# A change to a kernel

A Trainium2 kernel in raw Bass. Each change is traced through the code before it is run; then its result is given, and at the end why.

## The inputs

From the reference program:

~~~python
D_MODEL = 1024
BATCH = 1
SEQ = 1024
DEPTH = 1
DEC_BATCH = 8
DEC_SEQ = 1
PAST_LEN = 2048
PAGE_SIZE = 128
RW_HEADS = 8
RW_HEAD = 64
RW_WIDTH = RW_HEADS * RW_HEAD
DECAY_LORA = 64
AAA_LORA = 64
GATE_LORA = 128
RW_COLS = 3 * RW_WIDTH + DECAY_LORA + AAA_LORA + GATE_LORA
RW_GN_EPS = 1e-5 * RW_HEAD * RW_HEAD
DA_HEADS = 4
DA_QK = 64
DA_V = 2 * DA_QK
DA_QK_WIDTH = 2 * DA_HEADS * DA_QK
DA_V_WIDTH = DA_HEADS * DA_V
DA_COLS = 2 * DA_QK_WIDTH + DA_V_WIDTH
GATE_COLS = 2 * D_MODEL
IN_COLS = RW_COLS + DA_COLS + GATE_COLS
D_FF = 128 * ((8 * D_MODEL // 3 + 127) // 128)
ROPE_THETA = 10000.0
Q_BLOCK = 128
NORM_EPS = 1e-6
F32 = jnp.float32
kernel_name = "rwkv7_diffattn_macaron_hybrid_step"
~~~

The reference program's inputs, by name, type and shape:

~~~text
x_prompt: float32 [1, 1024, 1024]
x_sample: float32 [8, 1, 1024]
cache_k: float32 [1, 160, 128, 8, 64]
cache_v: float32 [1, 160, 128, 4, 128]
state_wkv: float32 [1, 8, 8, 64, 64]
state_shift: float32 [1, 8, 1792]
page_table: int32 [8, 16]
ffn1_norm: float32 [1, 1024]
ffn1_up: float32 [1, 1024, 5632]
ffn1_down: float32 [1, 2816, 1024]
mix_norm: float32 [1, 1024]
w_in: float32 [1, 1024, 5376]
gate_bias: float32 [1, 2048]
rw_mu: float32 [1, 1792]
rw_w0: float32 [1, 512]
rw_w2: float32 [1, 64, 512]
rw_a0: float32 [1, 512]
rw_a2: float32 [1, 64, 512]
rw_g2: float32 [1, 128, 512]
rw_k_k: float32 [1, 512]
rw_k_a: float32 [1, 512]
rw_r_k: float32 [1, 8, 64]
rw_ln_w: float32 [1, 512]
rw_ln_b: float32 [1, 512]
da_lq1: float32 [1, 64]
da_lk1: float32 [1, 64]
da_lq2: float32 [1, 64]
da_lk2: float32 [1, 64]
da_subln: float32 [1, 512]
w_proj_a: float32 [1, 512, 1024]
w_proj_b: float32 [1, 512, 1024]
w_out: float32 [1, 1024, 1024]
ffn2_norm: float32 [1, 1024]
ffn2_up: float32 [1, 1024, 5632]
ffn2_down: float32 [1, 2816, 1024]
final_norm: float32 [1024]
~~~

## The kernel

This version passes the check below. Parts that the changes do not touch are left out, as marked.

~~~python
import concourse.bass as bass
from concourse import mybir
from concourse.alu_op_type import AluOpType as ALU
from contextlib import ExitStack
import math
import numpy as np
F32 = mybir.dt.float32
F32R = mybir.dt.float32r
I32 = mybir.dt.int32
ACT = mybir.ActivationFunctionType
AX = mybir.AxisListType.X
ds = bass.ds
P = 128
D = 1024
KT = D // P
NP = 1024
NS = 8
NT = NP + NS
NCH = 3
# ... lines 20 to 22 left out
FT = 22
GROUP = 8
RW = 512
RW_COLS = 3 * RW + 256
ZT = RW_COLS // P
HP = 4
QT0, VT0, GT0 = ZT, ZT + 2 * HP, ZT + 3 * HP
GT = 2 * KT
C = 128
NC = NP // C
# ... lines 33 to 39 left out
SCALE = 64 ** -0.5
LOGDECAY = -math.exp(-0.5)
LEVELS = 5
PRODUCTS = [("b11", 0), ("t1", 4), ("t2", 2), ("b21", 0), ("t3", 2), ("t4", 6), ("b22", 4)]
NPROD = len(PRODUCTS)
# ... lines 45 to 49 left out
BEGIN = (CONV, 0)
PRODUCTS_OF = tuple(NPROD * (FT - b) for b in BEGIN)
# ... lines 52 to 73 left out
CONST_AT = {}
# ... lines 75 to 78 left out
def shape_constants():
# ... lines 80 to 102 left out
    inv = (np.float32(10000.0) ** (-np.arange(32, dtype=np.float32) / np.float32(32))).astype(np.float32)
# ... lines 104 to 112 left out
SIDE = sorted([(1, 3, "rows", 0, 0), (1, 4, "rows", 1, 0), (2, 1, "self", 0, 0), (15, 3, "z_rows", 0, 0)]
# ... lines 114 to 116 left out
NSIDE = len(SIDE)
# ... lines 118 to 120 left out
LINES = [
    [("x_loaded0", 16), ("a11_in_one", 16 * (FT - CONV)), ("k_back", 16), ("a11_in", 16 * FT)], [("x_loaded1", 16), ("a12_in_one", 16 * (FT - CONV)), ("q_back", 16), ("a12_in", 16 * FT)],
    [("x_loaded2", 16), ("a21_in_one", 16 * (FT - CONV)), ("cum_back0", 16), ("a21_in", 16 * FT)],
    [("x_loaded3", 16), ("a22_in_one", 16 * (FT - CONV)), ("cum_back1", 16), ("a22_in", 16 * FT)], [("x_loaded4", 16), ("state_loaded", 16 * NS)],
    [("x_loaded5", 16), ("g2_loaded", 16)], [("x_loaded6", 16), ("gd_back", 16)], [("x_loaded7", 16), ("lora_loaded", 32)],
    [("g_stored0_one", 32 * 6), ("x_saved", 16 * KT), ("gate_saved0", 8 * GT), ("g_stored0", 16 * FT)],
    [("params_loaded2", 16 * len(PARAMS)), ("g_stored1_one", 32 * 6), ("gate_saved1", 8 * GT), ("g_stored1", 16 * FT)],
    [("g_stored2_one", 32 * 6), ("rotary_loaded", 16), ("v_stored", 32), ("g_stored2", 16 * FT)], [("x_spilled0_one", 16), ("q_saved", 16 * HP), ("kk_back", 16 * HP), ("x_spilled0", 64)],
    [("x_spilled1_one", 16), ("k_saved", 16 * HP), ("b_back", 16 * HP), ("x_spilled1", 64)], [("x_in0_one", 16), ("k_stored0", 16 * HP), ("kp_back", 16 * HP), ("x_in0", 16)],
    [("x_in1_one", 16), ("k_stored1", 16 * HP), ("r_back", 16 * HP), ("x_in1", 16)], [("p_in_one", 64), ("row_stored", 32), ("v_back", 16 * HP), ("p_in", 64)],
# ... lines 131 to 144 stand in the diff
    [("ps_read_one", 6 * (FT - CONV)), ("q_diag", NS), ("ck_akr", NC), ("ps_read", 6 * FT)],
    [("gate_ready_one", FT - CONV), ("wsam_made", HP), ("ck_arb", NC), ("gate_ready", 2 * FT)],
# ... lines 147 to 158 stand in the diff
    [("s_max_all", 1), ("ck_kt", NC), ("b11_ready", 4), ("t2_ready", 2)],
]
PRIMED = {
# ... lines 162 to 164 left out
class Events(dict):
    def __init__(self, nc, ctx):
        super().__init__()
        self.nc, self.ctx, self.base = nc, ctx, {}
        for line in LINES:
            shared, total = self.make(line[0][0]), 0
# ... lines 171 to 183 left out
    def at(self, name, n):
        return self[name], n + self.base.get(name, 0)
def build(nc, A):
    ctx = ExitStack()
    with ctx:
        ev = Events(nc, ctx)
# ... lines 190 to 192 left out
        def at(name, cols, offset=None, dt=F32):
            if offset is None:
                offset = place[0]
                place[0] = (place[0] + cols * 4 + 31) // 32 * 32
            return nc.alloc_sbuf_tensor_at(name, [P, cols], dt, offset=offset)
# ... lines 198 to 204 left out
        def cols(name, first, n):
            return at(name, n, arena + first * TILE)[:, :]
        T = at("tmp", 2 * NT)[:, :].rearrange("p (s n) -> p s n", n=NT)
        rstd = at("rstd", NT)[:, :]
        rmix = at("rstd_mix", NT)[:, :]
# ... lines 210 to 216 left out
        small = at("small", 64)[:, :]
# ... lines 218 to 228 left out
        def K(name, n=None):
            width = n or dict(CONST_COLS)[name]
            first = CONST_AT[name]
            if first >= CONST_AT[LOOP_CONSTS]:
                first -= CONST_AT[LOOP_CONSTS]
                return masks[:, first:first + width]
            return const[:, first:first + width]
# ... lines 236 to 245 left out
        Q = tiles("q_rot", 0, HP)
        Kr = tiles("k_rot", 4, HP)
        rot = tiles("rotary", 28, 2)
        Vtok = cols("v_tok", 24, 8 * 512).rearrange("p (t n) -> p t n", n=512)
        kst = [cols(f"k_out{s}", 39, 1024)[:, 512 * s:512 * s + 512].rearrange("p (t n) -> p t n", n=P) for s in range(2)]
        srows = cols("sample_rows", 36, 1024)
        kring = cols("key_ring", 30, 8 * 512).rearrange("p (g j n) -> p g j n", g=2, j=4)
        prod = cols("kq_prod", 28, 4 * 512)
        SC = cols("score_sums", 34, 1024)
        lw2 = cols("lora_w2a2", 35, 1024)[:, 0:512]
        Qdg = cols("q_diag", 35, 1024)[:, 512:1024]
# ... lines 257 to 259 left out
        fac = tiles("factor", 36, 1)[:, 0, :]
        ring = tiles("z_ring", 37, 2)
# ... lines 262 to 268 stand in the diff
        Wp = cols("s_weights", 35, 512)
        sm = rstd[:, 0:512]
        osum = rstd[:, 512:1024]
        smax, ssum, sexp = sm[:, 0:64], sm[:, 128:192], sm[:, 192:256]
        wself = sm[:, 256:288]
        qrow = [rstd[:, 512 * s:512 * s + 512] for s in range(2)]
        smaxp, vw = sm[:, 352:416], sm[:, 416:420]
# ... lines 276 to 359 left out
        PS = ctx.enter_context(nc.psum_tensor("ps", [P, 8, 512], F32))
        PSf = PS[:, :, :].rearrange("p a n -> p (a n)")
# ... lines 362 to 364 left out
        def ps4(bank, first=0, n=64):
# ... lines 366 to 428 left out
        def bc(a, n):
            return a.broadcast_to([a.shape[0], a.shape[1], n])
# ... lines 431 to 434 left out
        def over_both(a):
            return a.unsqueeze(1).unsqueeze(1).broadcast_to([a.shape[0], 2, HP, a.shape[1]])
        def heads8(a):
            return a.rearrange("p x h n -> p (x h) n")
        halves = (slice(0, 64), slice(64, 128))
# ... lines 440 to 442 left out
        def settle(eng):
            if eng is nc.scalar:
                nc.scalar.activation(idle[:, 0:1], idle[:, 1:2], ACT.Copy)
# ... lines 446 to 453 stand in the diff
            return PS[:, bank, :].rearrange("p (x h n) -> p x h n", x=2, h=HP)
        def two_banks(bank, first):
            return PS[:, bank:bank + 2, first:first + HP * 64].rearrange("p x (h n) -> p x h n", h=HP)
        T1_PS, DX_PS, DY_PS, U_PS = [by_head(b) for b in (0, 1, 2, 7)]
        R_PS, LO_PS, L_PS, ABA_PS = [two_banks(b, n) for b, n in ((3, 0), (3, 256), (5, 0), (5, 256))]
        AKA_PS, AKR_PS, ABR_PS = [PS[:, b:b + 2, :].rearrange("p x (h n) -> p x h n", h=HP) for b in (5, 3, 5)]
# ... lines 460 to 472 stand in the diff
        @block.sync
        def _(sp):
# ... lines 475 to 484 left out
            def quarter(m, name, slot, j, s, k):
                up = wsrc[("ffn1_up", "ffn2_up")[m]]
                sp.dma_start(slot, up[:, k:k + 4, (j + s * FT) * P:(j + s * FT + 1) * P]).then_inc(ev[of(m, name)], 16)
            def block_loads(m):
# ... lines 489 to 495 left out
                for j in range(j0 + 1, FT):
                    done, sums = (j - j0 - 1) * NPROD, (j - j0 - 1) * 4
                    sp.wait_ge(*ev.at(of(m, "op_low"), done + 2))
                    sp.wait_ge(*ev.at(of(m, "sum_made"), sums + 3))
                    quarter(m, "a21_in", A21, j, 1, 0)
                    sp.wait_ge(*ev.at(of(m, "op_low"), done + 3))
                    sp.wait_ge(*ev.at(of(m, "sum_made"), sums + 4))
# ... lines 503 to 508 left out
                for g, (f0, n) in enumerate(GROUPS2):
                    for i in range(KT // 2):
                        for s in range(2):
                            if g == 0 and i == 0:
                                sp.wait_ge(*ev.at(of(m, "op_low"), PRODUCTS_OF[m] - (1 if m == 1 and s == 0 else 0)))
# ... lines 514 to 546 left out
            sp.dma_start(Kr, k_save.rearrange("h p n -> p h n")).then_inc(ev["k_back"], 16)
            sp.dma_start(Q, q_save.rearrange("h p n -> p h n")).then_inc(ev["q_back"], 16)
# ... lines 549 to 558 left out
            sp.wait_ge(*ev.at("scores_done", STEPS))
# ... lines 560 to 596 left out
        def _(pool):
# ... lines 598 to 704 left out
            for half in range(2):
                pool.wait_ge(*ev.at(f"kv_moved{half}", 2 * HP))
                pool.dma_start(A["v_prompt"][0, 0, half * 512:half * 512 + 512].rearrange("(t p) h d -> p t (h d)", p=P),
                               Vtok[:, 4 * half:4 * half + 4, :]).then_inc(ev["v_stored"], 16)
            pool.wait_ge(*ev.at("side_moved", SIDE_AT["rows", 1, 0]))
# ... lines 710 to 720 left out
            for n in range(UNITS):
# ... lines 722 to 729 left out
                if n >= ZT:
                    pool.wait_ge(*ev.at(f"gate_made{s}", p - ZPAIRS + 1))
                    pool.dma_start(g_save[n - ZT], T[:, s, :]).then_inc(ev[f"gate_saved{s}"], 16)
# ... lines 733 to 745 left out
                if n == 16:
                    pool.wait_ge(*ev.at("side_moved", SIDE_AT["z_rows", 0, 0]))
# ... lines 748 to 757 left out
            pool.wait_ge(*ev.at("z_stored0", 16 * ring_before(ZT)))
            pool.wait_ge(*ev.at("z_stored1", 16 * ring_before(ZT + 1)))
# ... lines 760 to 778 left out
            def bonus_products(c):
                cols = slice(c * C, NT if c == NC - 1 else (c + 1) * C)
                if c == NC - 1:
                    pool.wait_ge(*ev.at("rows_saved", 160))
                nc.gpsimd.tensor_tensor(Kf[:, :, cols], Rf[:, :, cols], Kf[:, :, cols], ALU.mult).then_inc(ev["ck_rk"], 1)
# ... lines 784 to 798 left out
                mask(c, 1)
            for done in ("kk_back", "b_back", "kp_back", "r_back"):
# ... lines 801 to 807 stand in the diff
            queries(0)
            first_masks(0)
# ... lines 810 to 829 left out
            for j in range(NCH):
                b = third_of(j)
                pool.wait_ge(*ev.at("y_used", NCH + j + 1))
                nc.gpsimd.tensor_tensor(CUM[:, :, b], CUM[:, :, b], ybonus[:, :, b], ALU.add).then_inc(ev["y_added"], 1)
            pool.wait_ge(*ev.at("ya_split", NCH))
# ... lines 835 to 845 left out
            pool.wait_ge(*ev.at("yb_split", NCH))
# ... lines 847 to 867 left out
            pool.wait_ge(*ev.at("product_done", last + 1))
            pool.dma_start(X2[:, 0:4, :], x_save[0:4].rearrange("k p n -> p k n")).then_inc(ev["x_in0"], 16)
            pool.wait_ge(*ev.at("product_done", last + 2))
# ... lines 871 to 873 left out
            pool.wait_ge(*ev.at("product_done", last + 7))
# ... lines 875 to 879 left out
        def _(act):
# ... lines 881 to 1049 left out
            for u in range(3 * HP):
# ... lines 1051 to 1053 left out
                if u == 3:
                    act.wait_ge(*ev.at("lam_sums", 1))
                    sc.activation(small[:, 0:2], PS[:, 7, 0:2], ACT.Exp).then_inc(ev["lam_exp"], 1)
                if u > HP:
                    move_rows(u - HP - 1)
            def side_move(i, k, kind, a, j):
                act.wait_ge(*ev.at("side_made", i + 1))
                src, third = PS[:, 6 + i % 2, :], slice(j * CH, (j + 1) * CH)
                if kind == "rows":
                    sc.activation(srows[0:NS, 512 * a:512 * a + 512], src[0:NS], ACT.Copy).then_inc(ev["side_moved"], 1)
                if kind == "q":
                    if a >= 2:
                        act.wait_ge(*ev.at("k_used1", 2 * (a - 1)))
                    sc.activation(qrow[a % 2], src, ACT.Copy).then_inc(ev["side_moved"], 1)
                if kind == "self":
# ... lines 1069 to 1071 left out
                    last.then_inc(ev["side_moved"], 1)
                if kind == "z_rows":
                    act.wait_ge(*ev.at("z_stored0", 16 * ring_before(ZT)))
                    sc.activation(zrow[0:9 * ZT, :], src[0:9 * ZT, 0:P], ACT.Copy).then_inc(ev["side_moved"], 1)
                if kind == "w":
                    if a and j == 0:
                        act.wait_ge(*ev.at("cum_made", 2 * a))
                    sc.activation(run[:, third], src[:, 0:CH], ACT.Sigmoid, bias=param("rw_w0", a)).then_inc(ev["side_moved"], 1)
                if kind == "a":
                    if a and j == 0:
                        act.wait_ge(*ev.at("prep_stored", 4 * 16 * a))
                    sc.activation(bh[:, third], src[:, 0:CH], ACT.Sigmoid, bias=param("rw_a0", a)).then_inc(ev["side_moved"], 1)
                if kind == "kk":
                    sc.activation(kktok[:, 0:16], src[:, 0:16], ACT.Sqrt)
                    sc.activation(kktok[0:NS, 16:18], src[0:NS, 16:18], ACT.Sqrt).then_inc(ev["side_moved"], 1)
                if kind == "back":
                    now = slice(3 * j * P, 3 * j * P + 3 * P if j < 2 else NT)
                    sc.activation(fac[:, now], src[:, 0:now.stop - now.start], ACT.Copy).then_inc(ev["side_moved"], 1)
            def squares(h):
# ... lines 1091 to 1093 left out
                sc.activation(kkh, kf[:, h, :], ACT.Copy, scale=param("rw_k_k", h)).then_inc(ev["kk_scaled"], 1)
# ... lines 1095 to 1099 left out
                sc.activation(fac, kkh, ACT.Square).then_inc(ev["kk_sq"], 1)
# ... lines 1101 to 1104 left out
            def factors(h):
                act.wait_ge(*ev.at("kk_made", h + 1))
                act.wait_ge(*ev.at("side_moved", SIDE_AT["a", h, 2]))
# ... lines 1108 to 1135 left out
            sc.activation(wsam, wsam, ACT.Exp, scale=LOGDECAY).then_inc(ev["w_sample"], 1)
            sc.activation(span, span, ACT.Exp, scale=LOGDECAY).then_inc(ev["ck_span"], 1)
            def sample_exp():
                act.wait_ge(*ev.at("s_shifted", 2))
# ... lines 1140 to 1156 stand in the diff
                    act.wait_ge(*ev.at("cum_back1", 16))
                for h in range(HP):
                    last = sc.activation(Pb[:, h, :], CUMX[h][:, c, :], ACT.Exp, scale=LOGDECAY)
                last.then_inc(ev["ck_p"], 1)
                for h in range(HP):
                    last = sc.activation(Pinv[:, h, :], CUMX[h][:, c, 1:C + 1], ACT.Exp, scale=-LOGDECAY)
# ... lines 1163 to 1175 stand in the diff
                if step == STEPS - 2:
                    act.wait_ge(*ev.at("cum_back0", 16))
                    act.wait_ge(*ev.at("gate_saved0", 8 * GT))
                    act.wait_ge(*ev.at("gate_saved1", 8 * GT))
# ... lines 1180 to 1191 stand in the diff
                    if FILL_STEP[4 * b + 3] == step:
                        act.wait_ge(*ev.at("value_used", 4 * b + 4))
                        sc.activation(osum, PS[:, 7, :], ACT.Copy).then_inc(ev["osum_moved"], 1)
            def move(c, k, dst):
                act.wait_ge(*ev.at("ck_tok", 3 * c + k + 1))
                sc.activation(dst, TOK_PS[k], ACT.Copy).then_inc(ev["ck_tok_moved"], 1)
# ... lines 1198 to 1200 left out
            def solution(p, half):
                act.wait_ge(*ev.at("ck_u", 2 * p + half + 1))
                q = halves[half]
                sc.activation(heads8(Us)[q], heads8(U_PS)[q], ACT.Copy, scale=-1.0).then_inc(ev["ck_u_moved"], 1)
            act.wait_ge(*ev.at("o_sample", NS))
            sc.activation(osq_sample, Q[:, :, NP:NT], ACT.Square).then_inc(ev["o_sq"], 1)
# ... lines 1207 to 1209 left out
            sc.activation(rmix[:, NP:NT], PS[:, 3, P:P + NS], ACT.Copy, scale=1.0 / P).then_inc(ev["o_rows"], 1)
            for c in range(NC + 1):
# ... lines 1212 to 1214 left out
                if c:
                    act.wait_ge(*ev.at("ck_r", p + 1))
                    sc.activation(Rs, R_PS, ACT.Copy).then_inc(ev["ck_r_moved"], 1)
                    if c == NC:
                        act.wait_ge(*ev.at("y_sample_in", 1))
                        sc.activation(Bf[:, :, NP:NT], CUM[:, :, NP:NT], ACT.Square).then_inc(ev["y_sample_sq"], 1)
                    solution(p, 0)
                if c < NC:
                    t1_move(c, 1)
                    act.wait_ge(*ev.at("ck_lo", c + 1))
                    sc.activation(LO[halves[0]], LO_PS[halves[0]], ACT.Copy).then_inc(ev["ck_lo_moved"], 1)
# ... lines 1226 to 1229 left out
                if c:
                    act.wait_ge(*ev.at("ck_y", p + 1))
                    sc.activation(CUM[:, :, p * C:(p + 1) * C], Y_PS, ACT.Copy)
                    sc.activation(Bf[:, :, p * C:(p + 1) * C], Y_PS, ACT.Square).then_inc(ev["ck_y_out"], 1)
# ... lines 1234 to 1242 left out
            sc.activation(Rf[:, 0, :], Rf[:, 0, :], ACT.Sqrt).then_inc(ev["y_root"], 1)
            act.wait_ge(*ev.at("o_inverse", 2 * HP))
            sc.activation(rmix, rmix, ACT.Sqrt).then_inc(ev["o_root"], 1)
            split(0, AT_MERGE)
            for j in range(NCH):
                b = third_of(j)
                act.wait_ge(*ev.at("y_used", 2 * NCH + j + 1))
                sc.activation(YA[0][:, :, b], CUM[:, :, b], ACT.Copy).then_inc(ev["ya_high"], 1)
# ... lines 1251 to 1264 left out
            def turned_halves(k):
                act.wait_ge(*ev.at("d_made", k + 1))
                sc.activation(X[:, k, :], X[:, k, :], ACT.Copy, scale=norm2(k)).then_inc(ev["x_scaled2"], 1)
                act.wait_ge(*ev.at("x_scaled2", k + 1))
                sc.activation(T1x[:, 0, 0, k, :], X[:, k, 0:HALF], ACT.Copy).then_inc(ev["t1_high"], 1)
            def square(k):
                if k >= 3:
                    act.wait_ge(*ev.at("sq_added", KT - 1 + k - 2))
                sc.activation(T[:, k % 2, :] if k else rstd, X[:, k, :], ACT.Square).then_inc(ev["sq_made"], 1)
            def lower_high(k):
                sc.activation(B2x[:, :, 0, k - 4, :], halved(X[:, k, :]), ACT.Copy, scale=norm2(k)).then_inc(ev["b2_high"], 1)
# ... lines 1276 to 1309 left out
        def _(dve):
            ev.prime(dve, "vector")
            v = nc.vector
            def in_turn(instruction):
                dve.drain()
# ... lines 1315 to 1520 left out
                    in_turn(v.tensor_copy(vsam[:, h, :], T[:, s, NP:NT]).then_inc(ev["vsam_made"], 1))
# ... lines 1522 to 1545 left out
            def decay_sums(h):
# ... lines 1547 to 1550 left out
                    done = v.tensor_tensor_scan(now, K("ones", C if 0 < c < NC else MID), now, 0.0, ALU.mult, ALU.add)
# ... lines 1552 to 1565 left out
                in_turn(v.tensor_tensor(cumx[:, :, 1:MID + 1], r3[:, :, 0:MID], bc(mid, MID), ALU.subtract).then_inc(ev["cum_made"], 1))
            def inverse_norms(h):
                dve.wait_ge(*ev.at("side_moved", SIDE_AT["kk", h, 0]))
                in_turn(v.tensor_scalar(kktok, kktok, 1e-12, None, ALU.max))
                in_turn(v.reciprocal(kktok, kktok).then_inc(ev["norm_inverse"], 1))
            def unit_keys(h):
                dve.wait_ge(*ev.at("side_moved", SIDE_AT["back", h, 2]))
# ... lines 1573 to 1575 left out
            for n in range(UNITS):
# ... lines 1577 to 1582 left out
                in_turn(v.tensor_tensor(ch3(z), dense[s], ch3(rmix), ALU.mult).then_inc(ev[f"psum_free{s}"], 1))
                if n < ZT:
# ... lines 1585 to 1591 left out
                    in_turn(v.tensor_copy(zlast[:, :, m:m + 1], z[:, NP - 1:NT].unsqueeze(2)).then_inc(ev["z_last"], 1))
# ... lines 1593 to 1617 left out
            def sample_softmax(piece):
                if piece == 0:
                    dve.wait_ge(*ev.at("s_max_all", 1))
                    dve.wait_ge(*ev.at("side_moved", SIDE_AT["self", 0, 0]))
                    in_turn(v.tensor_tensor(smax, smax, sself, ALU.max))
                    in_turn(v.tensor_tensor(VIEW_SC, VIEW_SC, pages(smax), ALU.subtract).then_inc(ev["s_shifted"], 1))
                    in_turn(v.tensor_tensor(sself, sself, smax, ALU.subtract).then_inc(ev["s_shifted"], 1))
                if piece == 1:
                    dve.wait_ge(*ev.at("s_exp", 2))
                    in_turn(v.tensor_reduce(smx, SC.rearrange("p (b g m) -> p b m g", b=NS, g=PAGES), AX, ALU.add)\
                        .then_inc(ev["s_sum_part"], 1))
                if piece == 2:
                    dve.wait_ge(*ev.at("s_sum", 1))
                    in_turn(v.tensor_tensor(ssum, sexp, PS[:, 7, 0:64], ALU.add))
                    in_turn(v.memset(PS[:, 7, :], 0.0))
                    in_turn(v.tensor_tensor(strip_sum, K("ident_stack")[:, 0:HP], K("ident_stack")[:, 32:32 + HP], ALU.add))
                    in_turn(v.reciprocal(ssum, ssum))
                    odd = ssum.rearrange("p (n a) -> p a n", a=2)[:, 1]
                    in_turn(v.tensor_scalar(odd, odd, small[:, 3:4], None, ALU.mult))
                    in_turn(v.tensor_tensor(VIEW_SC, VIEW_SC, pages(ssum), ALU.mult))
                    in_turn(v.tensor_tensor(sexp, sexp, ssum, ALU.mult))
                    two = SC.rearrange("p (n a) -> p a n", a=2)
                    in_turn(v.tensor_tensor(Wp, two[:, 0], two[:, 1], ALU.subtract).then_inc(ev["s_weights"], 1))
                    two = sexp.rearrange("p (n a) -> p a n", a=2)
                    in_turn(v.tensor_tensor(wself, two[:, 0], two[:, 1], ALU.subtract).then_inc(ev["s_weights"], 1))
                    dve.wait_ge(*ev.at("s_weights", 2))
            def sample_out(b):
                in_turn(v.tensor_tensor(vw.unsqueeze(2), vsam[:, :, b:b + 1],
                                wself.rearrange("p (b h) -> p h b", b=NS)[:, :, b:b + 1], ALU.mult))
                dve.wait_ge(*ev.at("osum_trans", b + 1))
# ... lines 1648 to 1665 stand in the diff
                dve.wait_ge(*ev.at("o_rows", qi + 1))
                in_turn(v.tensor_scalar(rmix[:, b], rmix[:, b], 0.0, EPS, ALU.max, ALU.add))
# ... lines 1668 to 1694 stand in the diff
            dve.wait_ge(*ev.at("value_used", 4 * NS))
            in_turn(v.memset(Ss[0], 0.0).then_inc(ev["ck_s"], 1))
            dve.wait_ge(*ev.at("ck_span", 1))
            dve.wait_ge(*ev.at("masks_loaded", 16))
            def wide(name):
                return K(name).unsqueeze(1).broadcast_to([P, 2 * HP, C])
            def blocks(c):
                x = heads8(Xs[c % 2])
                dve.wait_ge(*ev.at("ck_blocks", c + 1))
                if c:
                    dve.wait_ge(*ev.at("ck_mask", level(c - 1, LEVELS - 1)))
# ... lines 1706 to 1708 left out
            def level_sums(c, l):
                x, y = heads8(Xs[c % 2]), heads8(Ys[c % 2])
                if l < LEVELS - 1:
                    dve.wait_ge(*ev.at("ck_dx", c * (LEVELS - 1) + l + 1))
# ... lines 1713 to 1721 left out
            def next_state(p):
# ... lines 1723 to 1725 left out
                in_turn(v.tensor_tensor(new, new, bc(span[:, :, p:p + 1], 64), ALU.mult).then_inc(ev["ck_s"], 1))
# ... lines 1727 to 1731 left out
            def centred_values(c):
                dve.wait_ge(*ev.at("ck_tok_moved", 3 * c + 1))
# ... lines 1734 to 1745 left out
            def token_rows(p):
                cols = slice(p * C, NT if p == NC - 1 else (p + 1) * C)
# ... lines 1748 to 1750 left out
                in_turn(v.tensor_copy(Rf[:, 1, cols], PS[:, 7, n:2 * n]).then_inc(ev["ck_rows_in"], 1))
                in_turn(v.reciprocal(Rf[:, 0, cols], Rf[:, 0, cols]).then_inc(ev["y_inverse"], 1))
            ROW_OF = [0, 0, 1, 2, 2, 3, 3, 4, 4]
            def state_step(k):
                h, part = divmod(k, 9)
                S, n = St[:, h], 5 * h + ROW_OF[part]
                row = rowring[:, n % 2].rearrange("p j b -> p b j")
                if part in (0, 2, 3, 5, 7):
                    dve.wait_ge(*ev.at(f"row_back{n % 2}", 32 * (n // 2 + 1)))
                if part == 0:
                    in_turn(v.tensor_tensor(stm, S, row, ALU.mult).then_inc(ev["row_used"], 1))
                if part == 1:
                    in_turn(v.tensor_reduce(sa, stm, AX, ALU.add))
                if part == 2:
                    in_turn(v.tensor_tensor(S, S, row, ALU.mult).then_inc(ev["row_used"], 1))
                if part == 3:
                    in_turn(v.tensor_tensor(stm, sa.unsqueeze(2).broadcast_to([P, NS, 64]), row, ALU.mult).then_inc(ev["row_used"], 1))
# ... lines 1768 to 1774 left out
                if part == 7:
                    in_turn(v.tensor_tensor(stm, S, row, ALU.mult).then_inc(ev["row_used"], 1))
# ... lines 1777 to 1852 left out
            for j in range(NCH):
                b, scale = third_of(j), spread_at(3 * NCH + j)
# ... lines 1855 to 1960 left out
        def _(pe):
# ... lines 1962 to 2124 left out
            def turn_rows(i):
# ... lines 2126 to 2129 left out
                for half in range(2):
# ... lines 2131 to 2136 left out
                    last.then_inc(ev["kv_trans"], 1)
            for u in range(3 * HP):
# ... lines 2139 to 2142 left out
                if u == 2:
                    pe.wait_ge(*ev.at("lam_prod", 1))
                    mm(PS[:, 7, 0:1], K("top_ones"), small[:, 2:3], start=True, stop=True)
                    mm(PS[:, 7, 1:2], K("bottom_ones"), small[:, 2:3], start=True, stop=True).then_inc(ev["lam_sums"], 1)
# ... lines 2147 to 2150 left out
            heads = const[:, CONST_AT["top_ones"]:CONST_AT["top_ones"] + 2 * P].rearrange("p (a n) -> p a n", a=2)[:, :, 0]
            def side_piece(i, k, kind, a, j):
                if i >= 2:
                    pe.wait_ge(*ev.at("side_moved", i - 1))
# ... lines 2155 to 2157 left out
                if kind == "rows":
                    pe.wait_ge(*ev.at("vsam_made" if a else "ksam_made", HP if a else 1))
# ... lines 2160 to 2168 left out
                if kind == "z_rows":
                    pe.wait_ge(*ev.at("z_last", ZT))
# ... lines 2171 to 2191 left out
                last.then_inc(ev["side_made"], 1)
# ... lines 2193 to 2196 left out
            pe.wait_ge(*ev.at("side_moved", NSIDE))
# ... lines 2198 to 2201 left out
            def sample_sums():
                pe.wait_ge(*ev.at("s_sum_part", 1))
                pe.wait_ge(*ev.at("k_used1", 4 * NS // 2))
                mm(PS[:, 7, 0:64], K("ones"), smaxp, start=True, stop=True).then_inc(ev["s_sum"], 1)
# ... lines 2206 to 2217 left out
            def turn_sums(b):
                pe.wait_ge(*ev.at("osum_moved", b + 1))
                for h in range(HP):
# ... lines 2221 to 2259 stand in the diff
                for k in range(4 * NS):
                    if FILL_STEP[k] == step < FIRST and k % 4:
                        weight_values(k)
                for b in range(NS):
                    if FILL_STEP[4 * b + 3] == step - 1:
                        turn_sums(b)
# ... lines 2266 to 2274 stand in the diff
                    if FILL_STEP[f] == step and (step >= FIRST or f % 4 == 0):
                        weight_values(f)
            pe.wait_ge(*ev.at("v_back", 16 * HP))
            SQUARES = [(0, 0), (1, 1), (0, 1), (1, 0)]
            def blocks(c):
# ... lines 2280 to 2282 left out
                if c:
                    pe.wait_ge(*ev.at("ck_aka", c))
# ... lines 2285 to 2292 left out
                last.then_inc(ev["ck_blocks"], 1)
            def lower_products(c, l):
# ... lines 2295 to 2298 left out
                else:
                    pe.wait_ge(*ev.at("ck_x_level", c * (LEVELS - 1) + l))
# ... lines 2301 to 2305 left out
            def level_products(c, l):
# ... lines 2307 to 2312 left out
                if l < LEVELS - 1:
# ... lines 2314 to 2317 left out
                    last.then_inc(ev["ck_dx"], 1)
# ... lines 2319 to 2328 left out
            def turn(c, k, src):
                for h in range(HP):
                    last = nc.tensor.transpose(TOK_PS[k][:, h], src[:, h], K("ident"))
                last.then_inc(ev["ck_tok"], 1)
            def right_side(p):
                art, old = ar[p % 2], Ss[p % 2]
                pe.wait_ge(*ev.at("ck_tok_moved", 3 * p + 3))
                pe.wait_ge(*ev.at("ck_aka", p + 1))
# ... lines 2337 to 2377 left out
            def token_rows(p):
                cols = slice(p * C, NT if p == NC - 1 else (p + 1) * C)
                n = cols.stop - cols.start
# ... lines 2381 to 2384 left out
                for h in range(HP):
                    mm(PS[32 * h:32 * h + 2, 7, 0:n], row_scale, Bf[:, h, cols], start=True, stop=True)
                for h in range(HP):
                    last = mm(PS[32 * h:32 * h + 2, 7, n:2 * n], row_bonus[:, h], Kf[:, h, cols], start=True, stop=True)
# ... lines 2389 to 2395 stand in the diff
            last.then_inc(ev["o_sums"], 1)
            for c in range(NC + 1):
# ... lines 2398 to 2409 left out
                if c:
                    pe.wait_ge(*ev.at("ck_r_moved", p + 1))
                    pe.wait_ge(*ev.at("ck_y_level", level(p, LEVELS - 1)))
# ... lines 2413 to 2429 left out
                if run_level:
                    if c == 0:
                        pe.wait_ge(*ev.at("o_rows", 2 * HP))
# ... lines 2433 to 2468 left out
                pe.wait_ge(*ev.at("ck_tok_moved", 3 * c + 1))
# ... lines 2470 to 2597 left out
~~~

## The check

Each version is built for the chip and then run in the instruction-level simulator with its race detector on. The run must end, and the outputs must be finite and agree with the reference within bounds. A version can fail by a data race, a semaphore race, a deadlock, NaN or inf, wrong values, a read of memory that it has not written, or a refusal by the build. The simulator fills memory that was never written with NaN and refuses most reads of bytes that still belong to an earlier tile. The race detector takes semaphore waits and drains, with what follows from them, as order. Queue order serves between TensorE's matmuls and transposes, except in the row-tile case below; on another engine it does not order a compute instruction's write after an earlier compute instruction's read, whatever the distance. It also counts as data races, when nothing orders them, two engines on one PSUM bank and 32-partition quadrant, reads included; two matmuls from different row tiles of one tiling mode into one bank and quadrant; and two Pool instructions in which different Q7 cores both read or both write the same 16 partitions, the cores being counted from each operand's start partition. A wait on an engine's compute instruction covers its earlier compute instructions. Most reads of SBUF or PSUM bytes last written under another tensor's name are refused, padding included.

## Change 1, to the kernel above

~~~diff
--- before.py
+++ after.py
@@ -131,14 +131,14 @@
     [("pages_loaded", 16), ("kept_in_one", 32), ("masks_loaded", 16), ("x_back", 32)], [("l_in_one", 64), ("z_rows_stored", 32), ("wkv_stored", 16), ("l_in", 64)],
     [("state_stored", 16 * NS)],
     [("x_moved0", 9), ("kv_moved0", 8), ("probs_made", 64), ("ck_t1_moved", NC * LEVELS)],
-    [("x_moved1", 9), ("kv_moved1", 8), ("w_moved", 32), ("y_root", 1)],
-    [("x_high", 9), ("side_moved", NSIDE), ("o_moved", 32), ("ck_tok_moved", 24), ("ya_high", NCH)],
+    [("x_moved1", 9), ("kv_moved1", 8), ("w_moved", 27), ("y_root", 1)],
+    [("x_high", 9), ("side_moved", NSIDE), ("o_moved", 27), ("ck_tok_moved", 24), ("ya_high", NCH)],
     [("x_squared", 9), ("lam_exp", 1), ("z_act", 2), ("s_exp", 2), ("osum_moved", NS), ("ck_r_moved", NC), ("yb_high", NCH)],
     [("rstd_moved", 3), ("kk_scaled", HP), ("o_sq", 1), ("ck_u_moved", 2 * NC), ("merge_high", KT)],
     [("t_high_one", 11), ("kk_sq", HP), ("ck_y_out", NC), ("y_moved1", 4)], [("op_high_one", PRODUCTS_OF[0]), ("ck_lo_moved", NC), ("o_root", 1), ("op_high", NPROD * FT)],
     [("tok_clear", 1), ("par_moved", 2), ("x_scaled", 9), ("rope_done", 8), ("z_place", ZT), ("neg_max", 64),
      ("ck_lt", NC), ("yb_full", NCH), ("merge_full", KT), ("y_moved0", 5)],
-    [("x_low", 9), ("vsam_made", HP), ("z_last", ZT), ("w_ready", 32), ("ck_aka", NC), ("yb_split", NCH),
+    [("x_low", 9), ("vsam_made", HP), ("z_last", ZT), ("w_ready", 27), ("ck_aka", NC), ("yb_split", NCH),
      ("merged", KT)],
     [("op_low_one", PRODUCTS_OF[0]), ("ksam_made", 1), ("s_self_prod", 1), ("s_max_part", 1), ("s_shifted", 2), ("s_sum_part", 1),
      ("s_weights", 2), ("o_sample", NS), ("ck_x", NC), ("wkv_made", 1), ("op_low", NPROD * FT)],
@@ -147,12 +147,12 @@
     [("t_raw_one", 8), ("run_made", HP), ("ck_x_level", NC * (LEVELS - 1)), ("d_made", 4), ("t3_ready", 1)],
     [("kk_made", HP), ("ck_y_level", NC * LEVELS), ("ya_split", NCH), ("merge_a_free", KT)], [("t_low_one", 7), ("z_mixed", ZT), ("ck_r_full", NC), ("t23_made", 4)],
     [("norm_inverse", HP), ("ck_s", NC + 1), ("t4_made", 4)],
-    [("x_trans", 18), ("kv_trans", 16), ("scores_done", 32), ("ck_blocks", NC), ("y_trans", 9)],
+    [("x_trans", 18), ("kv_trans", 16), ("scores_done", 27), ("ck_blocks", NC), ("y_trans", 9)],
     [("par_trans", 2), ("rstd_rows", 2), ("lam_sums", 1), ("s_sum", 1),
      ("o_sums", 1), ("ck_dy", NC * LEVELS), ("wkv_trans", 1), ("y_parts", 4 * NCH), ("tok_summed", 1)],
-    [("product_done_one", PRODUCTS_OF[0]), ("side_made", NSIDE), ("w_trans_lo", 32), ("ck_tok", 24), ("product_done", NPROD * FT)],
+    [("product_done_one", PRODUCTS_OF[0]), ("side_made", NSIDE), ("w_trans_lo", 27), ("ck_tok", 24), ("product_done", NPROD * FT)],
     [("w_trans_hi", 16), ("ck_t1", NC * LEVELS), ("b11_high", 4), ("t3_high", 1)],
-    [("o_done", 32), ("ck_dx", NC * (LEVELS - 1)), ("merge_a", KT)],
+    [("o_done", 27), ("ck_dx", NC * (LEVELS - 1)), ("merge_a", KT)],
     [("value_used", 32), ("ck_r", NC), ("t1_high", 4), ("t4_high", 1)], [("osum_trans", NS), ("ck_u", 16), ("b2_high", 4)],
     [("sum_made_one", 4 * (FT - CONV)), ("z_diff", ZT), ("ck_mask", NC * LEVELS), ("sum_made", 4 * FT)], [("d_made_one", 4), ("b_made", HP), ("ck_at", NC), ("x_scaled2", 4)],
     [("kp_made", HP), ("ck_bt", NC), ("t2_high", 2)],
@@ -262,7 +262,7 @@
         zrow = cols("z_rows", 37, P)
         cum = tiles("cum_head", 39, 1)[:, 0, :]
         pr = tiles("probs", 8, 4)[:, :, 0:NP].rearrange("p (s m) n -> p s m n", m=2)
-        osq = cols("o_squares", 35, 1024)[:, 512:512 + P]
+        osq = cols("o_squares", 35, 1024)[:, 512:1024]
         osq_sample = cols("o_squares_sample", 35, 1024)[:, 512 + P:512 + P + HP * NS].rearrange("p (h b) -> p h b", h=HP)
         vring = at("value_ring", 8 * 512, base)[:, :].rearrange("p (g j n) -> p g j n", g=2, j=4)
         wT = [at(f"w_trans{s}", NP, base + (4 + s) * KT * P * 4)[:, :] for s in range(2)]
@@ -446,8 +446,19 @@
             else:
                 nc.gpsimd.tensor_tensor(idle[:, 2:3], idle[:, 1:2], idle[:, 1:2], ALU.add)
             eng.drain()
-        STEPS = 8 * HP
-        FILL_STEP = [s for s in range(HP, STEPS - 2) for _ in range(2 if s in (17, 19, 22, 25, 26, 28) else 1)]
+        BATCHES = [(0, range(0, 4)), (1, range(0, 2)), (1, range(2, 4))] + [(q, range(h, h + 1)) for q in range(2, 8) for h in range(HP)]
+        STEPS = len(BATCHES)
+        FIRST = 3 + 2 * HP
+        FILL_STEP = [s for s in range(3, STEPS - 2) for _ in range(2 if s in (12, 13, 14, 16, 17, 19, 20, 21, 22, 23) else 1)]
+        def heads_to(step):
+            return sum(len(BATCHES[n][1]) for n in range(step))
+        def opens_block(step):
+            return step > 0 and BATCHES[step][1][0] == 0
+        def softmax_columns(step):
+            n, at = 2 * len(BATCHES[step][1]), step % 2
+            if n == 2:
+                return [small[:, a:a + 2] for a in (16 + 4 * at, 18 + 4 * at, 28 + 2 * at, 24 + 2 * at)]
+            return [sm[:, a:a + n] for a in range(424 + 32 * at, 456 + 32 * at, 8)]
         def level(c, l):
             return c * LEVELS + l + 1
         def by_head(bank):
@@ -460,13 +471,13 @@
         heads = const[:, CONST_AT["top_ones"]:CONST_AT["top_ones"] + 2 * P].rearrange("p (a n) -> p a n", a=2)[:, :, 0]
         TOK_PS = [ps4(7, 0, C), ps4(7, 0, C), ps4(3, 0, C)]
         DS_PS, Y_PS = ps4(3), ps4(4, 0, C)
-        FIRST = 4 * HP
         def value_slot(f):
             if f % 3 == 2:
                 return T.rearrange("p s n -> p (s n)")[:, 0:4 * 512].rearrange("p (j n) -> p j n", j=4)
             return vring[:, f % 3]
-        def score_at(step, m):
-            return m * 512 + step % 2 * 1024 if step < FIRST else m * 1024
+        def score_at(step, m, i=0):
+            heads = len(BATCHES[step][1])
+            return (m * heads + i) * (512 // heads) + step % 2 * 1024 if step < FIRST else m * 1024
         VIEW_SC = SC.rearrange("p (b g m) -> p b g m", b=NS, g=PAGES)
         VIEW_W = Wp.rearrange("p (b g h) -> p b g h", b=NS, g=PAGES)
         block = ctx.enter_context(nc.Block())
@@ -801,7 +812,7 @@
                 pool.wait_ge(*ev.at(done, 16 * HP))
             pool.wait_ge(*ev.at("masks_loaded", 16))
             pool.wait_ge(*ev.at("w_trans_lo", STEPS - 1))
-            pool.wait_ge(*ev.at("w_trans_hi", STEPS - 1 - 4 * HP))
+            pool.wait_ge(*ev.at("w_trans_hi", STEPS - 1 - FIRST))
             pool.wait_ge(*ev.at("value_used", 4 * NS))
             gram_sides(0)
             keys(0)
@@ -1140,17 +1151,18 @@
                 sc.activation(SC, SC, ACT.Exp, scale=SCALE).then_inc(ev["s_exp"], 1)
                 sc.activation(sexp, sself, ACT.Exp, scale=SCALE).then_inc(ev["s_exp"], 1)
             def probs(step):
-                s, n = step % 2, (step // HP + 1) * P
+                s, (qi, group) = step % 2, BATCHES[step]
+                n, (shift, total, _, _) = (qi + 1) * P, softmax_columns(step)
                 if step >= FIRST:
                     act.wait_ge(*ev.at("o_done", step - 1))
                 elif step >= 2:
                     act.wait_ge(*ev.at("w_trans_lo", step - 1))
                 for m in range(2):
-                    act.wait_ge(*ev.at("neg_max", 2 * step + m + 1))
-                    b = score_at(step, m)
-                    sc.activation(pr[:, s, m, 0:n], PSf[:, b:b + n], ACT.Exp,
-                                  bias=small[:, 16 + 4 * s + m:17 + 4 * s + m], scale=SCALE,
-                                  accum_out=small[:, 18 + 4 * s + m:19 + 4 * s + m]).then_inc(ev["probs_made"], 1)
+                    for i in range(len(group)):
+                        k, b = m * len(group) + i, score_at(step, m, i)
+                        act.wait_ge(*ev.at("neg_max", 2 * heads_to(step) + k + 1))
+                        sc.activation(pr[:, s, m, i * n:(i + 1) * n], PSf[:, b:b + n], ACT.Exp, bias=shift[:, k:k + 1], scale=SCALE,
+                                      accum_out=total[:, k:k + 1]).then_inc(ev["probs_made"], 1)
             def decays(c):
                 if c:
                     act.wait_ge(*ev.at("ck_rt", c))
@@ -1163,13 +1175,13 @@
                 last.then_inc(ev["ck_p"], 1)
             probs(0)
             for step in range(STEPS):
-                qi, s = step // HP, step % 2
+                s, (qi, group) = step % 2, BATCHES[step]
                 if step + 1 < FIRST:
                     probs(step + 1)
                 act.wait_ge(*ev.at("w_trans_lo", step + 1))
                 if step >= FIRST:
                     act.wait_ge(*ev.at("w_trans_hi", step + 1 - FIRST))
-                n = (qi + 1) * P
+                n = (qi + 1) * P * len(group)
                 sc.activation(wT[s][:, 0:n], PSf[:, 4 * 512:4 * 512 + n], ACT.Copy).then_inc(ev["w_moved"], 1)
                 if FIRST <= step + 1 < STEPS:
                     probs(step + 1)
@@ -1180,12 +1192,14 @@
                     act.wait_ge(*ev.at("value_used", 4 * NS))
                     decays(0)
                 act.wait_ge(*ev.at("o_done", step + 1))
-                sc.activation(Q[:, step % HP, qi * P:(qi + 1) * P], PS[:, 6, 0:P], ACT.Copy)
-                if step and step % HP == 0:
-                    sc.activation(rmix[:, (qi - 1) * P:qi * P], PS[:, 6, P:2 * P], ACT.Copy, scale=1.0 / P).then_inc(ev["o_rows"], 1)
+                out = PS[:, 6, 0:len(group) * P]
+                sc.activation(Q[:, group[0]:group[-1] + 1, qi * P:(qi + 1) * P], out.rearrange("p (h n) -> p h n", n=P), ACT.Copy)
+                if opens_block(step):
+                    sums = PS[:, 5, 0:P] if qi < 3 else PS[:, 6, P:2 * P]
+                    sc.activation(rmix[:, (qi - 1) * P:qi * P], sums, ACT.Copy, scale=1.0 / P).then_inc(ev["o_rows"], 1)
                 if step == STEPS - 1:
                     sc.activation(rmix[0:96, qi * P:NP], PS[0:96, 6, P:2 * P], ACT.Copy, scale=1.0 / P)
-                sc.activation(osq, PS[:, 6, 0:P], ACT.Square).then_inc(ev["o_moved"], 1)
+                sc.activation(osq[:, 0:len(group) * P], out, ACT.Square).then_inc(ev["o_moved"], 1)
                 if step == 0:
                     sample_exp()
                 for b in range(NS):
@@ -1648,18 +1662,18 @@
                 in_turn(v.tensor_tensor(Q[:, :, NP + b:NP + b + 1], PS[:, 7, 0:HP].unsqueeze(2), vw.unsqueeze(2), ALU.add)\
                     .then_inc(ev["o_sample"], 1))
             def maxima(step):
-                qi, s = step // HP, step % 2
-                n = (qi + 1) * P
+                qi, group = BATCHES[step]
+                n, both, (shift, _, _, tops) = (qi + 1) * P, 2 * len(group), softmax_columns(step)
                 dve.wait_ge(*ev.at("scores_done", step + 1))
-                for a, k in ((0, 2),) if qi < 4 else ((0, 1), (1, 1)):
+                for a, k in ((0, both),) if step < FIRST else ((0, 1), (1, 1)):
                     b = score_at(step, 0)
-                    scores = PSf[:, b:b + 1024].rearrange("p (m n) -> p m n", m=2)[:, :, 0:n] if step < FIRST else \
+                    scores = PSf[:, b:b + 1024].rearrange("p (m n) -> p m n", m=both)[:, :, 0:n] if step < FIRST else \
                         PSf[:, 0:2048].rearrange("p (m n) -> p m n", m=2)[:, a:a + k, 0:n]
                     diag = scores[:, :, qi * P:n]
                     in_turn(v.tensor_tensor(diag, diag, K("causal").unsqueeze(1).broadcast_to([P, k, P]), ALU.add))
-                    top = small[:, 24 + 2 * s + a:24 + 2 * s + a + k]
+                    top = tops[:, a:a + k]
                     in_turn(v.tensor_reduce(top, scores, AX, ALU.max))
-                    in_turn(v.tensor_scalar(small[:, 16 + 4 * s + a:16 + 4 * s + a + k], top, -SCALE, None, ALU.mult)
+                    in_turn(v.tensor_scalar(shift[:, a:a + k], top, -SCALE, None, ALU.mult)
                             .then_inc(ev["neg_max"], k))
             def o_inverse(qi):
                 b = slice(qi * P, (qi + 1) * P if qi < 7 else NT)
@@ -1668,27 +1682,33 @@
                 in_turn(v.reciprocal(rmix[:, b], rmix[:, b]).then_inc(ev["o_inverse"], 1))
             maxima(0)
             maxima(1)
+            sample_softmax(0)
             for step in range(STEPS):
-                qi, s = step // HP, step % 2
-                n = (qi + 1) * P
-                dve.wait_ge(*ev.at("probs_made", 2 * step + 2))
-                inv = small[:, 28 + 2 * s:30 + 2 * s]
-                in_turn(v.reciprocal(inv, small[:, 18 + 4 * s:20 + 4 * s]))
-                in_turn(v.tensor_tensor(inv[:, 1:2], inv[:, 1:2], small[:, 3:4], ALU.mult))
-                p2 = pr[:, s, 1, 0:n]
-                in_turn(v.tensor_scalar(p2, p2, inv[:, 1:2], None, ALU.mult))
-                p1 = pr[:, s, 0, 0:n]
-                in_turn(v.scalar_tensor_tensor(p1, p1, inv[:, 0:1], p2, ALU.mult, ALU.subtract).then_inc(ev["w_ready"], 1))
+                s, (qi, group) = step % 2, BATCHES[step]
+                k, n, (_, total, inv, _) = len(group), (qi + 1) * P, softmax_columns(step)
+                dve.wait_ge(*ev.at("probs_made", 2 * heads_to(step + 1)))
+                in_turn(v.reciprocal(inv, total))
+                in_turn(v.tensor_scalar(inv[:, k:2 * k], inv[:, k:2 * k], small[:, 3:4], None, ALU.mult))
+                if k > 1:
+                    p1, p2 = [pr[:, s, m, 0:k * n].rearrange("p (h n) -> p h n", h=k) for m in range(2)]
+                    for m, p in ((1, p2), (0, p1)):
+                        in_turn(v.tensor_tensor(p, p, bc(inv[:, m * k:(m + 1) * k].unsqueeze(2), n), ALU.mult))
+                    in_turn(v.tensor_tensor(p1, p1, p2, ALU.subtract).then_inc(ev["w_ready"], 1))
+                else:
+                    p2 = pr[:, s, 1, 0:n]
+                    in_turn(v.tensor_scalar(p2, p2, inv[:, 1:2], None, ALU.mult))
+                    p1 = pr[:, s, 0, 0:n]
+                    in_turn(v.scalar_tensor_tensor(p1, p1, inv[:, 0:1], p2, ALU.mult, ALU.subtract).then_inc(ev["w_ready"], 1))
                 if step + 2 < FIRST:
                     maxima(step + 2)
                 if FIRST <= step + 1 < STEPS:
                     maxima(step + 1)
-                if step < 3:
+                if 0 < step < 3:
                     sample_softmax(step)
                 for b in range(NS):
                     if FILL_STEP[4 * b + 3] == step - 1:
                         sample_out(b)
-                if qi and step % HP == 1:
+                if opens_block(step - 1):
                     o_inverse(qi - 1)
             dve.wait_ge(*ev.at("gate_saved0", 8 * GT))
             dve.wait_ge(*ev.at("gate_saved1", 8 * GT))
@@ -2221,39 +2241,41 @@
                     last = mm(PS[:, 7, h:h + 1], osum[:, h * P:(h + 1) * P], strip_sum[:, h:h + 1], start=True, stop=True)
                 last.then_inc(ev["osum_trans"], 1)
             def scores(step):
-                qi, h = step // HP, step % HP
+                qi, group = BATCHES[step]
                 n = (qi + 1) * P
                 if step >= FIRST:
-                    pe.wait_ge(*ev.at("probs_made", 2 * step))
+                    pe.wait_ge(*ev.at("probs_made", 2 * heads_to(step)))
                 elif step >= 2:
-                    pe.wait_ge(*ev.at("probs_made", 2 * step - 2))
-                for m in range(2):
-                    q = halves[m]
-                    for j in range(0, n, 512):
-                        w = min(512, n - j)
-                        b = score_at(step, m) + j
-                        last = mm(PSf[:, b:b + w], Q[q, h, qi * P:n], Kr[q, h, j:j + w],
-                                  start=True, stop=True)
+                    pe.wait_ge(*ev.at("probs_made", 2 * heads_to(step - 1)))
+                for i, h in enumerate(group):
+                    for m in range(2):
+                        q = halves[m]
+                        for j in range(0, n, 512):
+                            w = min(512, n - j)
+                            b = score_at(step, m, i) + j
+                            last = mm(PSf[:, b:b + w], Q[q, h, qi * P:n], Kr[q, h, j:j + w],
+                                      start=True, stop=True)
                 last.then_inc(ev["scores_done"], 1)
-            def square_sum(step, bank, at):
-                row = 32 * (step % HP)
-                return mm(PS[row:row + 1, bank, at:at + P], K("ones")[:, 0:1], osq, start=True, stop=True)
+            def square_sums(step, bank, at):
+                for i, h in enumerate(BATCHES[step][1]):
+                    mm(PS[32 * h:32 * h + 1, bank, at:at + P], K("ones")[:, 0:1], osq[:, i * P:(i + 1) * P], start=True, stop=True)
             scores(0)
             scores(1)
-            for step in range(8 * HP):
-                qi, h, s = step // HP, step % HP, step % 2
+            for step in range(STEPS):
+                s, (qi, group) = step % 2, BATCHES[step]
+                blocks_of = [(i, t) for i in range(len(group)) for t in range(qi + 1)]
                 if step + 2 < FIRST:
                     scores(step + 2)
-                if FIRST <= step + 1 < 8 * HP:
+                if FIRST <= step + 1 < STEPS:
                     scores(step + 1)
                 if step == 2:
                     sample_sums()
                 pe.wait_ge(*ev.at("w_ready", step + 1))
                 pe.wait_ge(*ev.at("w_moved", step))
-                for t in range(qi + 1):
+                for t in range(len(blocks_of)):
                     last = nc.tensor.transpose(PS[:, 4 + t // 4, (t % 4) * P:(t % 4 + 1) * P],
                                                pr[:, s, 0, t * P:(t + 1) * P], K("ident"))
-                    if t == min(3, qi):
+                    if t == min(3, len(blocks_of) - 1):
                         last.then_inc(ev["w_trans_lo"], 1)
                     elif t == qi:
                         last.then_inc(ev["w_trans_hi"], 1)
@@ -2266,9 +2288,13 @@
                 pe.wait_ge(*ev.at("w_moved", step + 1))
                 if step:
                     pe.wait_ge(*ev.at("o_moved", step))
-                    square_sum(step - 1, 6, P)
-                for t in range(qi + 1):
-                    last = mm(PS[:, 6, 0:P], Vtok[:, t, h * P:(h + 1) * P], wT[s][:, t * P:(t + 1) * P],
+                    if BATCHES[step - 1][0] < 2:
+                        square_sums(step - 1, 5, 0)
+                    else:
+                        square_sums(step - 1, 6, P)
+                for n, (i, t) in enumerate(blocks_of):
+                    h = group[i]
+                    last = mm(PS[:, 6, i * P:(i + 1) * P], Vtok[:, t, h * P:(h + 1) * P], wT[s][:, n * P:(n + 1) * P],
                               start=(t == 0), stop=(t == qi))
                 last.then_inc(ev["o_done"], 1)
                 for f in range(4 * NS):
@@ -2389,7 +2415,7 @@
                 last.then_inc(ev["ck_rows"], 1)
             pe.wait_ge(*ev.at("o_moved", STEPS))
             blocks(0)
-            square_sum(STEPS - 1, 3, 0)
+            square_sums(STEPS - 1, 3, 0)
             pe.wait_ge(*ev.at("o_sq", 1))
             for h in range(HP):
                 last = mm(PS[32 * h:32 * h + 1, 3, P:P + NS], K("ones")[:, 0:1], osq_sample[:, h, :], start=True, stop=True)
~~~

### Trace

1. The hunks in order.
 - LINES: `w_moved`, `o_moved`, `w_ready`, `scores_done`, `w_trans_lo` and `o_done` go from 32 to 27. `w_trans_hi` stays 16, and `probs_made` and `neg_max` stay 64.
 - `osq` grows from 128 to 512 columns.
 - `BATCHES`, `STEPS`, `FIRST`, `FILL_STEP`, `heads_to`, `opens_block` and `softmax_columns` are added; `score_at` gains a head index.
 - The Pool wait on `w_trans_hi` becomes `STEPS - 1 - FIRST`.
 - ACT: `probs`, the `wT` copy, the copy out of bank 6, `o_rows` from bank 5 or 6, and a wider `osq`.
 - DVE: `maxima`, the normalisation, and `sample_softmax(0)` moved ahead of the loop.
 - PE: `scores`, `square_sums` into bank 5 or 6, transposes over `blocks_of`, value products per head, and the last square sum.

2. Counts. The batches are step 0 (qi 0, four heads), steps 1 and 2 (qi 1, two heads each), then 6 × 4 = 24 single heads from qi 2 to qi 7. `STEPS` = 27. `FIRST` = 3 + 8 = 11 is the first step of qi 4, since qi 2 takes steps 3–6 and qi 3 takes 7–10. `FILL_STEP` spans steps 3 to 24, which is 22 entries, and ten are doubled, which makes 32 = 4·NS. `heads_to(27)` = 32, so `neg_max` and `probs_made` end at 64. These totals agree. `w_trans_hi` should count steps 11 to 26, which is 16; its increments are traced in step 6.

3. Score addresses. Step 0 has `512 // 4` = 128 columns per score, (m·4+i)·128, filling 0 to 1023 in banks 0 and 1. Step 1 has 256 columns per score from 1024, in banks 2 and 3. Step 2 returns to bank 0. Does `scores(2)` overwrite banks still being read? It waits `probs_made` for 2·heads_to(1) = 8, which is all eight ACT reads of step 0. In `maxima`, `both` = 8 at step 0 gives a view of 8 × 128, and 4 × 256 at step 1. The addresses agree.

4. Statistics. Groups of four use `sm` columns 424, 432, 440 and 448, eight each. Step 1 uses 456 to 483, and step 2 uses 424 to 451. `smaxp` ends at 416 and `vw` at 420, and `osum` begins at 512 of `rstd`, so nothing overlaps. Step 2 reuses the columns of step 0: `maxima(2)` is issued on DVE after step 0's final normalisation, which goes through `in_turn` with its drain. ACT's accumulations for step 2 wait `neg_max`, which follows. The single-head columns in `small` stay within 16 to 31. This closes.

5. Does moving `sample_softmax(0)` ahead hang? It waits `s_max_all` and `side_moved`; the producer of `s_max_all` is in left-out lines. The consumer side is consistent: ACT's `sample_exp` runs after step 0 and waits `s_shifted` 2. DVE piece 1 runs at step 1, PE `sample_sums` at step 2, and DVE piece 2 after step 2. No printed line makes `s_max_all` depend on step 0.

6. The transposes. The new loop is `for t in range(len(blocks_of))` with
 `if t == min(3, len(blocks_of) - 1): last.then_inc(ev["w_trans_lo"], 1)` and
 `elif t == qi: last.then_inc(ev["w_trans_hi"], 1)`.
 Can the second branch fire for a step below 11?
 - Step 0: qi = 0 and four blocks, so the low test is t == 3. At t = 0 it is false and `t == qi` is true, so `w_trans_hi` becomes 1. At t = 3 `w_trans_lo` becomes 1.
 - Step 1: qi = 1 and 2 × 2 = 4 blocks. At t = 1 `w_trans_hi` becomes 2.
 - Step 2: the same, and `w_trans_hi` becomes 3.
 - Step 3: qi = 2, three blocks, low at t = 2, and qi equals that t, so the `elif` is not reached. Step 7: low at t = 3 = qi, again not reached.
 - Steps 11 to 26: one high increment each, so the total is 19 where LINES declares 16.

7. Does a consumer depend on the exact count? ACT does `act.wait_ge(*ev.at("w_trans_lo", step + 1))` and, for `step >= FIRST`, `act.wait_ge(*ev.at("w_trans_hi", step + 1 - FIRST))`. At step 11 that is low ≥ 12 and high ≥ 1. `w_trans_hi` has stood at 3 since step 2, so the second wait passes at once. Low 12 comes from t = 3 of step 11. PE then still has t = 4, which writes `PS[:, 5, 0:128]`. ACT's copy reads n = 5·128 = 640 columns from 4·512, which is bank 4 whole and the first 128 columns of bank 5.

8. Does anything else order that read after the t = 4 transpose? PE's next waits, such as `w_moved` 12, hold PE back behind ACT, not ACT behind PE. ACT's earlier waits (`o_done` 11, `probs_made`) concern step 10 or before. `w_trans_lo` covers only the transposes up to t = 3. So a TensorE write and a ScalarE read meet on bank 5, all quadrants, with no order. The Trainium skill's PSUM page says different engines must be semaphore-guarded by bank and quadrant, and that the hardware does not arbitrate.

9. Later trips. At step 15 (qi 5) the wait is high ≥ 5, and the count is already 7 before that step, while t = 4 and 5 are still to be written. At step 26 the wait is high ≥ 16, and 3 + 15 = 18 is already there. The whole range is unguarded. Pool's wait for `STEPS - 1 - FIRST` = 15 is met too early also, and `ck_t1` on the same semaphore starts with base 16 against a true 19, so its waits run three early. All these increments come from PE in order, so an earlier semaphore-race report is not evident.

10. The remaining PE and ACT work. `square_sums(0)` at step 1 writes bank 5 rows 0, 32, 64 and 96, and ACT reads bank 5 at step 1 after `o_done` 2, which follows it on PE. Step 2's square sums wait `o_moved` 2, which follows the `o_rows` copy in ACT's stream. At step 3 the sums of both qi 1 batches are in bank 5, rows 0 to 96. From step 4 they go to bank 6, columns 128 to 255, where `out` is only 128 wide. The value products of step 0 close each head's group before the next head starts in bank 6. `osq` at 512 columns is written under its own name before PE reads it, and PE waits `o_moved`. `osq_sample` is written after the loop. These places close.

11. Weighing. The three surplus `w_trans_hi` increments are certain on every schedule, and they remove the only order between the upper transposes and ACT's copy from step 11 on. Stale weights and early `ck_t1` waits would follow, but the unordered bank 5 access is met first. The forecast is a data race on PSUM bank 5 at step 11.

Verdict before the run: it fails with a data race (chance of passing: 3 in 100).

### Result

The version failed with a data race.

~~~text
PsumBankConflict: PSUM bank conflict (core 0): Activation READ(ps) and the earlier PE WRITE(ps) both use PSUM bank 5, partitions 0-31, and nothing orders them: the earlier instruction is PE instruction #8737 and engine Activation is only synchronized with PE instructions through #8736.
Prior Instruction I-23877 :  PE Matmult out=[dt.float32@ps_set+2560:[[4096, 128], [1, 128]]] in=[dt.float32@const_58_set:[[832, 128], [1, 128]], dt.float32@probs_101_set+2576:[[4128, 128], [1, 128]]] start_tensor_calc=True stop_tensor_calc=True is_transpose=True tile_size=(128, 128) tile_position=(0, 0)  update:S[s_w_trans_hi]++1
Current Instruction I-7436 : ACT Activation wait:S[s_w_trans_hi]>=1 out=[dt.float32@w_trans1_106_set:[[1024, 128], [1, 640]]] in=[dt.float32@ps_set+2048:[[4096, 128], [1, 640]], 0, 1, 0] func=ActivationFunctionType.Copy  update:S[s_x_moved1]++1
~~~

## Trying a fix

Steps 6 to 8 found it: `I-23877`, t = 4 of step 11, writes bank 5; `I-7436` passes `s_w_trans_hi>=1` early. The high increment must mark the last block only. Also, `FILL_STEP` pairs values 11 and 12, 23 and 24, 27 and 28, crossing samples before `turn_sums`.

~~~diff
--- before.py
+++ after.py
@@ -450,5 +450,5 @@
         STEPS = len(BATCHES)
         FIRST = 3 + 2 * HP
-        FILL_STEP = [s for s in range(3, STEPS - 2) for _ in range(2 if s in (12, 13, 14, 16, 17, 19, 20, 21, 22, 23) else 1)]
+        FILL_STEP = [s for s in range(3, STEPS - 2) for _ in range(2 if s in (12, 14, 15, 16, 17, 18, 19, 20, 21, 22) else 1)]
         def heads_to(step):
             return sum(len(BATCHES[n][1]) for n in range(step))
@@ -2278,5 +2278,5 @@
                     if t == min(3, len(blocks_of) - 1):
                         last.then_inc(ev["w_trans_lo"], 1)
-                    elif t == qi:
+                    elif t == len(blocks_of) - 1:
                         last.then_inc(ev["w_trans_hi"], 1)
                 for k in range(4 * NS):
~~~

Steps 0 to 10 now raise only the low count, so `w_trans_hi` ends at 16. The new list still has ten doubled steps and 32 entries; every value 4b + 4 comes a step after 4b + 3, so `turn_sums(b)` precedes it in bank 7. `weight_values` is left out, so its waits, likely on `o_sample`, remain the main risk, with the denser fills. A pass is more likely than not. Chance of passing: 72 in 100.

The patched version failed with a data race.

~~~text
RaceCondition: Single-core race (core 0)
WRITE(chunk_work_116) without proper synchronization with prior op WRITE(probs_101) which is DVE instruction #1138, but this WRITE is only synchronized with DVE instructions through #1132.
Prior Instruction I-11950 : DVE TensorScalarPtr out=[dt.float32@probs_101_set:[[4128, 128], [1, 1024]]] in=[dt.float32@probs_101_set:[[4128, 128], [1, 1024]], dt.float32@small_65_set+28:[[64, 128], [1, 1]], dt.float32@probs_101_set+1032:[[4128, 128], [1, 1024]]] op0=AluOpType.mult reverse0=False op1=AluOpType.subtract reverse1=False apply_transpose=False is_tensor_scalar_addr=False is_scalar_tensor_tensor=True is_tensor_tensor_scan=False negate_second_output=False  update:S[s_x_low]++1
[cut]
~~~

### A second try, on top of the first

The bank 5 fault is gone; another one that it hid now shows. `I-11950` is a `w_ready` write on `probs` offset 0 and `small` column 28, so an even step, 1024 columns wide: slot 0 of `pr` at step 26. The message is cut before the writer of `chunk_work_116`; likely it is Pool's `gram_sides(0)`, which follows `decays(0)`, which ACT issues at `STEPS - 2` after `probs(26)`. The six instructions from #1132 to #1138 fit: two of `sample_out`, four of normalisation, after the last `neg_max`. With 32 steps the last used slot 1, and slot 0 was free by `STEPS - 1` transposes, which Pool also waits for. `STEPS` = 27 turns `step % 2` round. A repair must give the last step slot 1 of `pr` and `wT` on every engine; this keeps all early chunk work as placed.

~~~diff
--- before.py
+++ after.py
@@ -1152,5 +1152,5 @@
                 sc.activation(sexp, sself, ACT.Exp, scale=SCALE).then_inc(ev["s_exp"], 1)
             def probs(step):
-                s, (qi, group) = step % 2, BATCHES[step]
+                s, (qi, group) = (step + STEPS) % 2, BATCHES[step]
                 n, (shift, total, _, _) = (qi + 1) * P, softmax_columns(step)
                 if step >= FIRST:
@@ -1176,5 +1176,5 @@
             probs(0)
             for step in range(STEPS):
-                s, (qi, group) = step % 2, BATCHES[step]
+                s, (qi, group) = (step + STEPS) % 2, BATCHES[step]
                 if step + 1 < FIRST:
                     probs(step + 1)
@@ -1685,5 +1685,5 @@
             sample_softmax(0)
             for step in range(STEPS):
-                s, (qi, group) = step % 2, BATCHES[step]
+                s, (qi, group) = (step + STEPS) % 2, BATCHES[step]
                 k, n, (_, total, inv, _) = len(group), (qi + 1) * P, softmax_columns(step)
                 dve.wait_ge(*ev.at("probs_made", 2 * heads_to(step + 1)))
@@ -2263,5 +2263,5 @@
             scores(1)
             for step in range(STEPS):
-                s, (qi, group) = step % 2, BATCHES[step]
+                s, (qi, group) = (step + STEPS) % 2, BATCHES[step]
                 blocks_of = [(i, t) for i in range(len(group)) for t in range(qi + 1)]
                 if step + 2 < FIRST:
~~~

(26 + 27) % 2 is 1, so step 26 takes slot 1 and step 25 slot 0, whose transposes are what ACT and Pool wait for before the chunk work. All four users of `pr` and `wT` change together; score banks and statistics columns keep `step % 2`. The new risk is at the start: step 0 now writes slot 1 first, and the earlier users of those bytes stand in left-out lines. A pass is likely. Chance of passing: 77 in 100.

The patched version passed the check.

The run confirms both patches together, in the simulator and not on a chip. They cure the two reported races. The `FILL_STEP` hunk was never run alone. The first try guessed at `weight_values`, the second at the writer of `chunk_work_116`. Batching is kept; no wait is added. The placement of `chunk_work_116` against `pr`, and the earlier users of the bytes that step 0 now writes first, stand in left-out lines; for those only the run speaks. The second try's "must" is too strong: later waits in ACT and Pool could mend the second race instead, giving up the early start of the chunk work, but that was not run.

## Why change 1 failed

The rule that decides the first race is the Trainium skill's PSUM page: a TensorE write and a ScalarE read on one bank and quadrant need a semaphore between them. Before the change each step had qi + 1 blocks, so the high increment came only from the steps that wrote bank 5.

The chip is exposed to the same fault: the page says such a pair raises `PSUM_COLLISION` and can return wrong data. That comes from the page; the message reports only the missing order.

The second race is one of order in SBUF. Work that starts one step before the end, with no wait for the last step, may reuse only the buffer that the last step does not use. With the chunk buffers placed as here, an even number of steps protected that; an odd number needs a change, such as the slots turned round or a wait for the last step's use.

The trace in hindsight. The forecast was right. Step 6 decided it, by running the `elif` for steps 0 to 2, and steps 7 and 8 followed it to the pair in the message. The trace missed the second race: step 2 counts 27 steps, but no step asks which slot the last one then uses.

Step 8 is false in "`o_done` 11, `probs_made`) concern step 10 or before": ACT increments `probs_made`, and `probs(11)` waits `neg_max` 33 and 34, which belong to step 11. Those follow `scores(11)`, issued before the transposes, so the conclusion stands.

Step 4 is false in "so nothing overlaps": `qrow[0]` is `rstd` columns 0 to 511, the same bytes as `sm`. What orders its last use before the new statistics is in left-out lines; the patched version keeps these columns and passed.

Step 1 is false where it lists `STEPS`, `FIRST` and `FILL_STEP` as added: the diff removes earlier definitions of all three and gives them new values. Nothing in the forecast rests on that.

Step 5 rested on left-out lines for `s_max_all`; the patched version keeps that move and passed. The premature `ck_t1` waits of step 9 were never reported; the first try removes their cause.

To carry over. When batching changes how many blocks a step has, recount every increment that a loop places by comparing an index with the old bound, the early steps included: a surplus there can satisfy a later wait before its producer has run. When it changes the number of steps, check also which of two alternating buffers the last step uses.
